# A change to a kernel

A Trainium2 kernel in Tile. Each change is traced through the code before it is run; then its result is given, and at the end why.

## The inputs

From the reference program:

~~~python
D_MODEL = 2048
BATCH = 1
SEQ = 256
DEPTH = 2
HEAD_DIM = 128
N_HEADS_TOTAL = D_MODEL // HEAD_DIM
N_FOX = N_HEADS_TOTAL // 2
N_DIFF = N_HEADS_TOTAL - N_FOX
FOX_WIDTH = N_FOX * HEAD_DIM
DIFF_WIDTH = N_DIFF * HEAD_DIM
MIX_WIDTH = FOX_WIDTH + DIFF_WIDTH
DIFF_QK_DIM = HEAD_DIM // 2
D_FF = 4 * D_MODEL
ROPE_THETA = 500000.0
ROT_DIM = DIFF_QK_DIM // 4
BLOCK_Q = 128
ALPHA = (2.0 * DEPTH) ** 0.25
BETA = (8.0 * DEPTH) ** -0.25
LN_EPS = 1e-5
RMS_EPS = 1e-5
ADA_SCALE = 0.5
_SIZES = [FOX_WIDTH, FOX_WIDTH, FOX_WIDTH, N_FOX, DIFF_WIDTH, DIFF_WIDTH, DIFF_WIDTH]
IN_COLS = sum(_SIZES)
_SPLITS = [int(v) for v in np.cumsum(_SIZES)[:-1]]
kernel_name = "hybrid_fox_diffattn_deepnorm_adaln"
_drawn_inputs = setup_inputs
def setup_inputs(seed: int = 0) -> dict:
    key = jax.random.key(seed)
    ks = jax.random.split(key, 20)
    f32 = jnp.float32
    x = jax.random.normal(ks[0], (BATCH, SEQ, D_MODEL), f32)
    c = jax.random.normal(ks[1], (BATCH, D_MODEL), f32)
    positions = jnp.broadcast_to(jnp.arange(SEQ, dtype=jnp.int32)[None, :], (BATCH, SEQ))
    w_ada = jax.random.normal(ks[2], (DEPTH, D_MODEL, 6 * D_MODEL), f32) * (ADA_SCALE * D_MODEL ** -0.5)
    b_ada = jax.random.normal(ks[3], (DEPTH, 6 * D_MODEL), f32) * 0.02
    col_scale = jnp.concatenate([
        jnp.ones((2 * FOX_WIDTH,), f32), jnp.full((FOX_WIDTH,), BETA, f32),
        jnp.ones((N_FOX + 2 * DIFF_WIDTH,), f32), jnp.full((DIFF_WIDTH,), BETA, f32)])
    w_in = jax.random.normal(ks[4], (DEPTH, D_MODEL, IN_COLS), f32) * (D_MODEL ** -0.5) * col_scale
    b_f = 2.0 + 0.5 * jax.random.normal(ks[5], (DEPTH, N_FOX), f32)
    lambda_q1 = jax.random.normal(ks[6], (DEPTH, DIFF_QK_DIM), f32) * 0.1
    lambda_k1 = jax.random.normal(ks[7], (DEPTH, DIFF_QK_DIM), f32) * 0.1
    lambda_q2 = jax.random.normal(ks[8], (DEPTH, DIFF_QK_DIM), f32) * 0.1
    lambda_k2 = jax.random.normal(ks[9], (DEPTH, DIFF_QK_DIM), f32) * 0.1
    subln_g = 1.0 + 0.02 * jax.random.normal(ks[10], (DEPTH, HEAD_DIM), f32)
    w_o = jax.random.normal(ks[11], (DEPTH, MIX_WIDTH, D_MODEL), f32) * (MIX_WIDTH ** -0.5) * BETA
    ln1_g = 1.0 + 0.02 * jax.random.normal(ks[12], (DEPTH, D_MODEL), f32)
    ln1_b = 0.02 * jax.random.normal(ks[13], (DEPTH, D_MODEL), f32)
    w_up = jax.random.normal(ks[14], (DEPTH, D_MODEL, D_FF), f32) * (D_MODEL ** -0.5)
    w_down = jax.random.normal(ks[15], (DEPTH, D_FF, D_MODEL), f32) * (D_FF ** -0.5) * BETA
    ln2_g = 1.0 + 0.02 * jax.random.normal(ks[16], (DEPTH, D_MODEL), f32)
    ln2_b = 0.02 * jax.random.normal(ks[17], (DEPTH, D_MODEL), f32)
    return {"x": x, "c": c, "positions": positions, "w_ada": w_ada, "b_ada": b_ada,
            "w_in": w_in, "b_f": b_f, "lambda_q1": lambda_q1, "lambda_k1": lambda_k1,
            "lambda_q2": lambda_q2, "lambda_k2": lambda_k2, "subln_g": subln_g,
            "w_o": w_o, "ln1_g": ln1_g, "ln1_b": ln1_b, "w_up": w_up, "w_down": w_down,
            "ln2_g": ln2_g, "ln2_b": ln2_b}
def setup_inputs(seed=0):
    import zlib
    import numpy as np
    out = dict(_drawn_inputs(seed))
    spreads = {}
    factors = {'b_f': 198.592,
     'lambda_q1': 39.584,
     'lambda_k1': 4.29,
     'lambda_q2': 7.972,
     'lambda_k2': 4.619,
     'subln_g': 8.0}
    for name, (base, spread) in spreads.items():
        noise = np.random.default_rng([zlib.crc32(name.encode()), seed]).standard_normal(out[name].shape)
        drawn = base * np.exp(spread * noise) if base else spread * noise
        out[name] = __import__('jax').numpy.asarray(drawn.astype(out[name].dtype))
    for name, factor in factors.items():
        out[name] = (out[name] * factor).astype(out[name].dtype)
    return out
~~~

## The kernel

This version passes the check below.

~~~python
import math
from contextlib import ExitStack
import numpy as np
import concourse.bass as bass
import concourse.tile as tile
from concourse import mybir
from concourse.masks import make_identity
from concourse._compat import with_exitstack
F32 = mybir.dt.float32
F32R = mybir.dt.float32r
I32 = mybir.dt.int32
AF = mybir.ActivationFunctionType
ALU = mybir.AluOpType
PSUM = bass.MemoryType.PSUM
P = 128
D = 2048
S = 256
NT = S // P
KT = D // P
DEPTH = 2
HD = 128
NF = 8
ND = 8
FW = NF * HD
DFF = 4 * D
GRP = 2048
ROT = 16
HALF = ROT // 2
THETA = 500000.0
ALPHA = (2.0 * DEPTH) ** 0.25
LN_EPS = 1e-5
RMS_EPS = 1e-5
BIG = 1e30
CW = 512
OFF_FQ, OFF_FK, OFF_FV = 0, FW, 2 * FW
OFF_FF = 3 * FW
OFF_DQ = OFF_FF
OFF_DK = OFF_DQ + FW
OFF_DV = OFF_DK + FW
RAW_BUFS = 7
W_BUFS = 3
G_BUFS = 10
E1_BUFS = 8
E2_BUFS = 5
PASSES = [(0, 4), (4, 8), (8, 12), (12, 16)]
SKIP = 2
AHEAD = 10
TAIL = (8, 12)
OTAIL = 8
HOLDS = {(0, 3): 6, (1, 0): 12, (1, 3): 12}
LEAD = 8
WAIT = ((50, 0), (40, 40))
GAP = 2
LATER = 2
PREP = 3
FSTART = 3
STEP = ((2, 2), (2, 2))
RATES = ((0.8, 0.8, 1.0, 0.6, 1.2), (1.1, 0.53, 0.64, 0.25))
def lambda_init(layer):
    return 0.8 - 0.6 * math.exp(-0.3 * layer)
def short(v, bits):
    m, e = math.frexp(v)
    return math.ldexp(float(round(m * 2**bits)), e - bits)
@with_exitstack
def decoder(ctx: ExitStack, tc: tile.TileContext, x, c, positions, w_ada_T, w_ada_G, b_ada, w_in, w_f, b_f,
            lambda_q1, lambda_k1, lambda_q2, lambda_k2, subln_g, w_o, ln1_g, ln1_b, w_up, w_down,
            ln2_g, ln2_b, out):
    nc = tc.nc
    const = ctx.enter_context(tc.tile_pool(name="const", bufs=1))
    big = ctx.enter_context(tc.tile_pool(name="big", bufs=1))
    wp = ctx.enter_context(tc.tile_pool(name="wp", bufs=1))
    gp = ctx.enter_context(tc.tile_pool(name="gp", bufs=1))
    sm = ctx.enter_context(tc.tile_pool(name="sm", bufs=2))
    psum = ctx.enter_context(tc.tile_pool(name="psum", bufs=4, space=PSUM))
    def bank():
        return psum.tile([P, 512], F32, tag="bank", name="bank", bufs=4)
    def mm():
        return psum.tile([P, 512], F32, tag="mm", name="mm", bufs=4)
    def g4(shape, name, dtype=F32):
        return gp.tile(shape, dtype, tag="g4", name=name, bufs=G_BUFS)
    def e1(shape, name, dtype=F32):
        return sm.tile(shape, dtype, tag="e1", name=name, bufs=E1_BUFS)
    def e2(shape, name):
        return sm.tile(shape, F32, tag="e2", name=name, bufs=E2_BUFS)
    crow = e1([KT, P], "crow")
    nc.sync.dma_start(crow, c.rearrange("b (a p) -> (b a) p", p=P))
    ident = const.tile([P, P], F32, name="ident")
    make_identity(nc, ident)
    pc = bank()
    nc.tensor.transpose(pc[:, 0:KT], crow, ident[0:KT, 0:KT])
    cact = const.tile([P, KT], F32, name="cact")
    nc.scalar.activation(cact, pc[:, 0:KT], AF.Silu)
    xacc = big.tile([P, NT, D], F32, name="xacc")
    one = const.tile([P, 1], F32, name="one")
    nc.vector.memset(one, 1.0)
    ones_r = const.tile([P, P], F32R, name="ones_r")
    nc.vector.memset(ones_r.bitcast(F32), 1.0)
    badaT = []
    def bias_T(l):
        r1 = e1([96, P], "r1")
        nc.sync.dma_start(r1, b_ada[l].rearrange("(a p) -> a p", p=P))
        pv = bank()
        nc.tensor.transpose(pv[:, 0:96], r1, ident[0:96, 0:96])
        bT = const.tile([P, 96], F32, name=f"badaT{l}")
        nc.vector.tensor_copy(bT, pv[:, 0:96])
        badaT.append(bT)
    def split_w(raw, a, b, into=None):
        if into is None:
            wh = wp.tile([P, a, b], F32R, tag="wh", name="wh", bufs=W_BUFS)
            wl = wp.tile([P, a, b], F32R, tag="wl", name="wl", bufs=W_BUFS)
        else:
            wh, wl = into
        nc.scalar.copy(wh, raw)
        nc.vector.tensor_sub(wl, raw, wh.bitcast(F32))
        return wh, wl
    def wload(src, a, b, into=None):
        raw = wp.tile([P, a, b], F32, tag="raw", name="raw", bufs=RAW_BUFS)
        nc.sync.dma_start(raw, src)
        return split_w(raw, a, b, into)
    def ada_add(acc, raw, kt, fresh):
        k = cact[:, kt:kt + 1]
        if fresh:
            nc.vector.tensor_scalar(acc, raw, k, None, ALU.mult)
        else:
            nc.vector.scalar_tensor_tensor(acc, raw, k, acc, ALU.mult, ALU.add)
    def ada_T(l, vec, kt0):
        acc = gp.tile([P, 2, CW], F32, tag="acc", name="acc", bufs=1)
        for kt in range(KT):
            raw = wp.tile([P, 2, CW], F32, tag="raw", name="rawa", bufs=RAW_BUFS)
            nc.sync.dma_start(raw, w_ada_T[l, vec // 3, kt0 // 4, kt])
            ada_add(acc, raw, kt, kt == 0)
            if kt < KT - 1:
                yield 1
        def finish():
            pss = []
            for i in range(2):
                ps = bank()
                for f in range(4):
                    nc.tensor.transpose(ps[:, f * P:(f + 1) * P], acc[:, i, f * P:(f + 1) * P], ident)
                pss.append(ps)
            yield
            for i, ps in enumerate(pss):
                red = sm.tile([P, 4], F32, tag="red", name="red")
                nc.vector.reduce_sum(red, ps.rearrange("p (f k) -> p f k", f=4), axis=mybir.AxisListType.X)
                s0 = (vec + i) * KT + kt0
                nc.vector.scalar_tensor_tensor(modT[l, vec + i][:, kt0:kt0 + 4], red, float(i),
                                               badaT[l][:, s0:s0 + 4], ALU.add, ALU.add)
        pending[(l, vec, kt0)] = [0, finish()]
        yield 1
    def ada_G(l, vec):
        gates[l, vec] = []
        for half in range(2):
            c0 = vec * D + half * 1024
            acc = gp.tile([P, 1024], F32, tag="acc", name="acc", bufs=1)
            nc.gpsimd.memset(acc, 0.0)
            nc.sync.dma_start(acc[0:1, :], b_ada[l:l + 1, c0:c0 + 1024])
            for kt in range(KT):
                raw = wp.tile([P, 1024], F32, tag="raw", name="rawa", bufs=RAW_BUFS)
                nc.sync.dma_start(raw, w_ada_G[l, vec // 3, half, kt])
                ada_add(acc, raw, kt, False)
                if kt < KT - 1:
                    yield 1
            hi, lo = split_w(acc.unsqueeze(1), 1, 1024)
            g = g4([P, 1024], f"gate{l}_{vec}_{half}")
            gates[l, vec].append(g)
            def finish(g=g, hi=hi, lo=lo):
                for q in range(2):
                    qs = slice(q * CW, (q + 1) * CW)
                    ps = bank()
                    nc.tensor.matmul(ps, lhsT=ones_r, rhs=hi[:, 0, qs], start=True, stop=False)
                    nc.tensor.matmul(ps, lhsT=ones_r, rhs=lo[:, 0, qs], start=False, stop=True)
                    nc.scalar.activation(g[:, qs], ps, AF.Identity, bias=one)
                yield
            pending[(l, vec, "gate", half)] = [0, finish()]
            yield 1
    modT = {}
    gates = {}
    ready = set()
    pending = {}
    side = []
    rate = [0.0, 0.0]
    later = []
    hold = [0]
    nop = lambda: None
    def want_mod(l, vec, kts=range(0, KT, 4)):
        for v in (vec, vec + 1):
            if (l, v) not in modT:
                modT[l, v] = const.tile([P, KT], F32, name=f"mod{l}_{v}")
        return [ada_T(l, vec, kt0) for kt0 in kts]
    def side_rate(per_block):
        rate[0] = per_block
    def settle(*keys):
        for k in list(keys or pending):
            while k in pending and (keys or pending[k][0] <= count[0]):
                if next(pending[k][1], keys) is keys:
                    del pending[k]
                    ready.add(k)
                elif not keys:
                    pending[k][0] = count[0] + LATER
                    break
    def side_pop():
        settle()
        try:
            return next(side[0])
        except StopIteration:
            side.pop(0)
            return 0
    def side_step():
        rate[1] += rate[0]
        while rate[1] >= 1.0 and side:
            rate[1] -= side_pop()
        if not side:
            rate[1] = 0.0
    def side_flush():
        while side:
            side_pop()
        settle(*pending)
    def gate_part(key, half):
        side_until(key + ("gate", half))
        return gates[key][half]
    def side_until(*keys):
        while True:
            settle(*keys)
            if all(k in ready for k in keys):
                break
            side_pop()
    tasks = []
    count = [0]
    def spawn(gen, after=0):
        tasks.append([count[0] + after, gen])
    def run_tasks(now=None):
        for t in list(tasks):
            if t[0] <= count[0] or now:
                try:
                    t[0] = count[0] + next(t[1])
                except StopIteration:
                    tasks.remove(t)
    def finish_tasks():
        while tasks:
            run_tasks(True)
    def block(src, a, b, into=None, quiet=False):
        count[0] += 1
        run_tasks()
        settle()
        if hold[0] > 0:
            hold[0] -= 1
        elif not quiet:
            side_step()
        if later:
            later.pop(0)()
        return wload(src, a, b, into)
    def mm3(o, hi, lo, wh, wl, start, stop):
        nc.tensor.matmul(o, lhsT=hi, rhs=wh, start=start, stop=False)
        nc.tensor.matmul(o, lhsT=hi, rhs=wl, start=False, stop=False)
        nc.tensor.matmul(o, lhsT=lo, rhs=wh, start=False, stop=stop)
    def proj(po, lhs, wrows, c0, kt0, kt1, first=True, last=True):
        for kb in range(kt0, kt1, 2):
            wh, wl = block(wrows(kb, c0), 2, CW)
            need_h(kb + AHEAD)
            for j in range(2):
                kt = kb + j
                for t in range(NT):
                    mm3(po[t], lhs(kt, 0, t), lhs(kt, 1, t), wh[:, j, :], wl[:, j, :],
                        first and kt == kt0, last and kt == kt1 - 1)
    def proj_T(po, hT, wrows, c0, kt0, kt1, first=True, last=True):
        for kb in range(kt0, kt1, 2):
            wh, wl = block(wrows(kb, c0), 2, CW)
            need_h(kb + AHEAD)
            for j in range(2):
                kt = kb + j
                for f in range(4):
                    cs = slice(f * P, (f + 1) * P)
                    o = po[f // 2][:, (f % 2) * S:(f % 2 + 1) * S]
                    nc.tensor.matmul(o, lhsT=wh[:, j, cs], rhs=hT[:, kt, 0, :],
                                     start=first and kt == kt0 and f % 2 == 0, stop=False)
                    nc.tensor.matmul(o, lhsT=wh[:, j, cs], rhs=hT[:, kt, 1, :], start=False, stop=False)
                    nc.tensor.matmul(o, lhsT=wl[:, j, cs], rhs=hT[:, kt, 0, :], start=False,
                                     stop=last and kt == kt1 - 1 and f % 2 == 1)
    def proj_tail(po, lhs, wrows, c0, kt0, kt1, done):
        room = big.tile([P, 4, 2, 2, CW], F32R, tag="hT", name="room")
        ws = []
        for i, kb in enumerate(range(kt0, kt1, 2)):
            ws.append(block(wrows(kb, c0), 2, CW, (room[:, i, 0], room[:, i, 1]) if i < 4 else None))
        for t in range(NT):
            for kt in range(kt0, kt1):
                wh, wl = ws[(kt - kt0) // 2]
                j = (kt - kt0) % 2
                mm3(po[t], lhs(kt, 0, t), lhs(kt, 1, t), wh[:, j, :], wl[:, j, :], False, kt == kt1 - 1)
            done(t)
    def blocks_of(w, first=0):
        return lambda kb, c0: w[c0 // CW, (first + kb) // 2]
    mask = const.tile([P, 2, P], F32, name="mask")
    tri = const.tile([P, 2, P], F32, name="tri")
    sel = const.tile([P, NF], F32, name="sel")
    FL = const.tile([P, S], F32R, name="FL")
    FG = const.tile([P, S], F32, name="FG")
    rowc = const.tile([4 * NF, 5], F32, name="rowc")
    mhalf = const.tile([P, 2], F32, name="mhalf")
    sinT = const.tile([P, NT, HALF], F32, name="sinT")
    cosT = const.tile([P, NT, HALF], F32, name="cosT")
    neglam = const.tile([P, DEPTH], F32, name="neglam")
    subg = const.tile([P, DEPTH], F32, name="subg")
    bfb = const.tile([P, DEPTH, NF], F32, name="bfb")
    lnT = const.tile([P, 4, DEPTH, KT], F32, name="lnT")
    def masks():
        nc.gpsimd.memset(mhalf, -0.5)
        nc.gpsimd.memset(mask, 0.0)
        nc.gpsimd.affine_select(out=mask[:, 1, :], in_=mask[:, 1, :], compare_op=ALU.is_ge, fill=BIG,
                                base=0, pattern=[[-1, P]], channel_multiplier=1)
        nc.gpsimd.memset(tri, 1.0)
        nc.gpsimd.affine_select(out=tri[:, 0, :], in_=tri[:, 0, :], compare_op=ALU.is_ge, fill=0.0,
                                base=0, pattern=[[1, P]], channel_multiplier=-1)
        nc.gpsimd.memset(sel, 0.0)
        nc.gpsimd.memset(FL.bitcast(F32), 0.0)
        nc.gpsimd.memset(FG, 0.0)
        for i in range(4):
            nc.gpsimd.affine_select(out=sel, in_=sel, compare_op=ALU.not_equal, fill=1.0, base=-NF * i,
                                    pattern=[[-1, NF]], channel_multiplier=1)
        nc.gpsimd.memset(rowc, 1.0)
        for i in range(4):
            for base, sign in ((-NF * i, 1), (NF * (i + 1) - 1, -1)):
                nc.gpsimd.affine_select(out=rowc[:, i:i + 1], in_=rowc[:, i:i + 1], compare_op=ALU.is_ge,
                                        fill=0.0, base=base, pattern=[[0, 1]], channel_multiplier=sign)
        nc.gpsimd.affine_select(out=rowc[:, 4:5], in_=rowc[:, 4:5], compare_op=ALU.is_ge, fill=0.0,
                                base=-2 * NF, pattern=[[0, 1]], channel_multiplier=1)
    def constants():
        pos_i = const.tile([P, NT], I32, name="pos_i")
        nc.sync.dma_start(pos_i, positions[0].rearrange("(t p) -> p t", p=P))
        yield
        pos_f = const.tile([P, NT], F32, name="pos_f")
        nc.vector.tensor_copy(pos_f, pos_i)
        inv_freq = np.float32(THETA) ** (-np.arange(0, ROT, 2, dtype=np.float32) / np.float32(ROT))
        shp = [P, NT, HALF]
        ang = const.tile(shp, F32, name="ang")
        for i in range(HALF):
            nc.vector.tensor_scalar(ang[:, :, i], pos_f, float(inv_freq[i]), None, ALU.mult)
        RND = 1.5 * 2.0**23
        turn = const.tile(shp, F32, name="turn")
        nc.vector.tensor_scalar(turn, ang, 1.0 / (2 * math.pi), None, ALU.mult)
        nc.vector.tensor_scalar(turn, turn, RND, None, ALU.add)
        nc.vector.tensor_scalar(turn, turn, -RND, None, ALU.add)
        th = const.tile(shp, F32, name="th")
        nc.vector.tensor_scalar(th, turn, RND * 2.0**11, None, ALU.add)
        nc.vector.tensor_scalar(th, th, -RND * 2.0**11, None, ALU.add)
        tl = const.tile(shp, F32, name="tl")
        nc.vector.tensor_sub(tl, turn, th)
        c1 = short(2 * math.pi, 11)
        c2 = short(2 * math.pi - c1, 11)
        c3 = 2 * math.pi - c1 - c2
        for part, coef in ((th, c1), (tl, c1), (th, c2), (tl, c2), (turn, c3)):
            nc.vector.scalar_tensor_tensor(ang, part, -coef, ang, ALU.mult, ALU.add)
        PI_IN = 3.1415925
        nc.vector.tensor_scalar(ang, ang, PI_IN, -PI_IN, ALU.min, ALU.max)
        nc.scalar.activation(sinT, ang, AF.Sin)
        nc.scalar.activation(cosT, ang, AF.Sin, scale=0.5)
        nc.vector.tensor_mul(cosT, cosT, cosT)
        nc.vector.tensor_scalar(cosT, cosT, -2.0, 1.0, ALU.mult, ALU.add)
        r2 = e1([P, P], "r2")
        for i, v in enumerate((ln1_g, ln1_b, ln2_g, ln2_b)):
            nc.sync.dma_start(r2[i * 32:(i + 1) * 32], v.rearrange("l (a p) -> (l a) p", p=P))
            yield
        pv = bank()
        nc.tensor.transpose(pv[:, 0:P], r2, ident)
        nc.vector.tensor_copy(lnT, pv[:, 0:P].rearrange("p (v l a) -> p v l a", v=4, l=DEPTH))
        nc.sync.dma_start(bfb, b_f.rearrange("(o l) n -> o l n", o=1).broadcast_to([P, DEPTH, NF]))
        yield
        nc.sync.dma_start(subg, subln_g.rearrange("l p -> p l"))
        yield
        dots = const.tile([P, 2, DEPTH], F32, name="dots")
        for i, (a, b) in enumerate(((lambda_q1, lambda_k1), (lambda_q2, lambda_k2))):
            ta = e1([P, DEPTH, 64], "ta")
            tb = e1([P, DEPTH, 64], "tb")
            for dst, v in ((ta, a), (tb, b)):
                nc.sync.dma_start(dst, v.rearrange("(o l) n -> o l n", o=1).broadcast_to([P, DEPTH, 64]))
                yield
            nc.vector.tensor_mul(ta, ta, tb)
            nc.vector.reduce_sum(dots[:, i, :], ta, axis=mybir.AxisListType.X)
        ex = const.tile([P, 2, DEPTH], F32, name="ex")
        nc.scalar.activation(ex, dots, AF.Exp)
        nc.vector.tensor_sub(neglam, ex[:, 1, :], ex[:, 0, :])
        for l in range(DEPTH):
            nc.vector.tensor_scalar(neglam[:, l:l + 1], neglam[:, l:l + 1], -lambda_init(l), None, ALU.add)
            nc.vector.tensor_scalar(subg[:, l:l + 1], subg[:, l:l + 1], 1.0 - lambda_init(l), None, ALU.mult)
        bias_T(1)
    h_steps = [None, KT, KT]
    def need_h(upto):
        while h_steps[1] < min(upto, h_steps[2]):
            h_steps[1] = next(h_steps[0])
    turned = {}
    def turn(k2):
        pt = bank().rearrange("p (a s) -> p a s", a=2)
        for j in range(2):
            for t in range(NT):
                nc.tensor.transpose(pt[:, j, t * P:(t + 1) * P],
                                    xacc[:, t, (k2 + j) * P:(k2 + j + 1) * P], ident)
        return pt
    def make_h(hT, A, B, kt0, kt1, coef=None):
        for k2 in range(kt0, kt1, 2):
            if coef is not None and k2 % 4 == 0:
                coef(k2)
            pt = turned.pop(k2) if k2 in turned else turn(k2)
            h32 = e2([P, 2, S], "h32")
            for j in range(2):
                kt = k2 + j
                nc.scalar.activation(h32[:, j, :], pt[:, j, :], AF.Identity,
                                     bias=B[:, kt:kt + 1], scale=A[:, kt:kt + 1])
            nc.vector.tensor_copy(hT[:, k2:k2 + 2, 0, :], h32)
            nc.vector.tensor_sub(hT[:, k2:k2 + 2, 1, :], h32, hT[:, k2:k2 + 2, 0, :].bitcast(F32))
            yield k2 + 2
    def add_gated(po, key, ch, stats, last, tiles=range(NT)):
        g = gate_part(key, ch // 2)[:, (ch % 2) * CW:(ch % 2 + 1) * CW]
        cs = slice(ch * CW, (ch + 1) * CW)
        for t in tiles:
            tmp = e2([P, CW], "tmp")
            nc.vector.tensor_mul(tmp, po[t], g)
            nc.vector.tensor_add(xacc[:, t, cs], xacc[:, t, cs], tmp)
            if last:
                nc.vector.bn_stats(stats[:, t, ch, :], xacc[:, t, cs])
    def row_stats(stats, t):
        mv = sm.tile([P, 2], F32, tag="mv", name="mv")
        nc.vector.bn_aggr(mv, stats[:, t])
        ve = sm.tile([P, 1], F32, tag="ve", name="ve")
        nc.vector.tensor_scalar(ve, mv[:, 1:2], LN_EPS, None, ALU.add)
        rs = sm.tile([P, 1], F32, tag="rs", name="rs")
        nc.gpsimd.tensor_tensor(rs, ve, mhalf[:, 0:1], ALU.pow)
        return mv[:, 0:1], rs
    def normalize(t, q, mean, rs):
        xs = xacc[:, t, q * CW:(q + 1) * CW]
        nc.vector.tensor_scalar(xs, xs, mean, rs, ALU.subtract, ALU.mult)
    def norm_first(stats):
        ms = row_stats(stats, 0)
        for q in range(4):
            normalize(0, q, *ms)
    def norm_h(stats, A, B, coef, key, end=KT):
        ms = [None] + [row_stats(stats, t) for t in range(1, NT)]
        hT = big.tile([P, KT, 2, S], F32R, tag="hT", name="hT")
        def steps():
            for q in range(4):
                for t in range(1, NT):
                    normalize(t, q, *ms[t])
                yield from make_h(hT, A, B, q * 4, q * 4 + 4, coef)
        h_steps[:] = [steps(), 0, end]
        hold[0] = HOLDS[key]
        need_h(AHEAD)
        return hT
    def affine_later(g, b):
        def piece(ch):
            cs = slice(ch * CW, (ch + 1) * CW)
            gb = e2([P, CW], "gb")
            nc.sync.dma_start(gb, g[:, cs].broadcast_to([P, CW]))
            bb = e2([P, CW], "bb")
            nc.sync.dma_start(bb, b[:, cs].broadcast_to([P, CW]))
            for t in range(NT):
                xs = xacc[:, t, cs]
                nc.vector.scalar_tensor_tensor(xs, xs, ALPHA, gb, ALU.mult, ALU.mult)
                nc.vector.scalar_tensor_tensor(xs, bb, ALPHA, xs, ALU.mult, ALU.add)
        pieces = [lambda ch=ch: piece(ch) for ch in range(4)]
        return pieces
    def do_later(pieces, wait=4, every=2):
        later.extend([nop] * wait)
        for p in pieces:
            later.extend([p] + [nop] * every)
    def final_rows():
        res = []
        for ch in range(4):
            cs = slice(ch * CW, (ch + 1) * CW)
            gb = g4([P, 2, CW], "gbf")
            nc.sync.dma_start(gb[:, 0, :], ln2_g[DEPTH - 1:DEPTH, cs].broadcast_to([P, CW]))
            nc.sync.dma_start(gb[:, 1, :], ln2_b[DEPTH - 1:DEPTH, cs].broadcast_to([P, CW]))
            res.append(gb)
        return res
    def final(stats, t, gbs):
        mean, rs = row_stats(stats, t)
        for ch in range(4):
            cs = slice(ch * CW, (ch + 1) * CW)
            xs = xacc[:, t, cs]
            nc.vector.scalar_tensor_tensor(xs, xs, mean, gbs[ch][:, 0, :], ALU.subtract, ALU.mult)
            nc.vector.scalar_tensor_tensor(xs, xs, rs, gbs[ch][:, 1, :], ALU.mult, ALU.add)
            nc.sync.dma_start(out[0, t * P:(t + 1) * P, cs], xs)
    def split_out(dst, kt, src):
        nc.scalar.copy(dst[:, kt, 0, :], src)
        nc.vector.tensor_sub(dst[:, kt, 1, :], src, dst[:, kt, 0, :].bitcast(F32))
    def heads_T(raw, name):
        oT = g4([P, 4, S], name)
        for h2 in range(0, 4, 2):
            pt = bank().rearrange("p (a s) -> p a s", a=2)
            for j in range(2):
                for t in range(NT):
                    nc.tensor.transpose(pt[:, j, t * P:(t + 1) * P],
                                        raw[:, t, (h2 + j) * HD:(h2 + j + 1) * HD], ident)
            nc.scalar.copy(oT[:, h2:h2 + 2, :], pt)
        return oT
    def softmax_rows(ps, qt):
        nk = (qt + 1) * P
        m = mask[:, 1, :] if qt == 0 else mask.rearrange("p a k -> p (a k)")
        s = e1([P, S], "s")[:, 0:nk]
        mn = sm.tile([P, 1], F32, tag="mn", name="mn", bufs=4)
        nc.vector.tensor_tensor_reduce(s, ps, m, 1.0, 3.0e38, ALU.add, ALU.min, mn)
        su = sm.tile([P, 1], F32, tag="su", name="su", bufs=4)
        nc.scalar.activation(s, s, AF.Exp, bias=mn, scale=-1.0, accum_out=su)
        rs = sm.tile([P, 1], F32, tag="rs4", name="rs", bufs=4)
        nc.vector.reciprocal(rs, su)
        return s, rs
    def probs_T(p0, p1):
        pt = bank()
        nc.tensor.transpose(pt[:, 0:P], p0, ident)
        nc.tensor.transpose(pt[:, P:2 * P], p1[:, 0:P], ident)
        nc.tensor.transpose(pt[:, 2 * P:3 * P], p1[:, P:2 * P], ident)
        pT = sm.tile([P, 3 * P], F32, tag="pT", name="pT", bufs=2)
        nc.scalar.copy(pT, pt[:, 0:3 * P])
        return pT
    def fox_head(h, qT, kT, V, FR, MX):
        j = h % 4
        ps = bank().rearrange("p (a s) -> p a s", a=2)
        pr = []
        for qt in range(NT):
            nk = (qt + 1) * P
            nc.tensor.matmul(ps[:, qt, 0:nk], lhsT=qT[:, j, qt * P:(qt + 1) * P], rhs=kT[:, j, 0:nk],
                             start=qt == 0, stop=False)
        for qt in range(NT):
            nk = (qt + 1) * P
            nc.tensor.matmul(ps[:, qt, 0:nk], lhsT=FL[:, qt * P:(qt + 1) * P], rhs=FR[:, j, 0:nk],
                             start=False, stop=qt == NT - 1)
        for qt in range(NT):
            p, rs = softmax_rows(ps[:, qt, 0:(qt + 1) * P], qt)
            nc.scalar.mul(p, p, rs)
            pr.append(p)
        yield GAP
        pT = probs_T(*pr)
        yield GAP
        po = bank()
        v = V[h // 4][:, :, (h % 4) * HD:(h % 4 + 1) * HD]
        nc.tensor.matmul(po[:, 0:S], lhsT=v[:, 0, :], rhs=pT[:, 0:S], start=True, stop=False)
        nc.tensor.matmul(po[:, P:S], lhsT=v[:, 1, :], rhs=pT[:, S:S + P], start=False, stop=True)
        split_out(MX, h, po[:, 0:S])
    def diff_head(l, h, qT, kT, V, MX):
        j = h % 4
        pss = [bank().rearrange("p (a s) -> p a s", a=2) for _ in range(2)]
        for qt in range(NT):
            nk = (qt + 1) * P
            for cc in range(2):
                rr = slice(cc * 64, cc * 64 + 64)
                nc.tensor.matmul(pss[cc][:, qt, 0:nk], lhsT=qT[rr, j, qt * P:(qt + 1) * P],
                                 rhs=kT[rr, j, 0:nk], start=True, stop=True)
        pr = []
        for qt in range(NT):
            nk = (qt + 1) * P
            p1, r1 = softmax_rows(pss[1][:, qt, 0:nk], qt)
            nc.vector.tensor_mul(r1, r1, neglam[:, l:l + 1])
            nc.scalar.mul(p1, p1, r1)
            p0, r0 = softmax_rows(pss[0][:, qt, 0:nk], qt)
            nc.vector.scalar_tensor_tensor(p0, p0, r0, p1, ALU.mult, ALU.add)
            pr.append(p0)
        yield GAP
        pT = probs_T(*pr)
        yield GAP
        po = bank()
        v = V[h // 4][:, :, (h % 4) * HD:(h % 4 + 1) * HD]
        nc.tensor.matmul(po[:, 0:P], lhsT=pT[:, 0:P], rhs=v[:, 0, :], start=True, stop=True)
        nc.tensor.matmul(po[:, P:S], lhsT=pT[:, P:S], rhs=v[:, 0, :], start=True, stop=False)
        nc.tensor.matmul(po[:, P:S], lhsT=pT[:, S:S + P], rhs=v[:, 1, :], start=False, stop=True)
        ms = sm.tile([P, NT], F32, tag="ms", name="ms")
        o = e1([P, NT, HD], "o")
        for qt in range(NT):
            nc.scalar.activation(o[:, qt, :], po[:, qt * P:(qt + 1) * P], AF.Square, accum_out=ms[:, qt:qt + 1])
        nc.vector.tensor_scalar(ms, ms, 1.0 / HD, RMS_EPS, ALU.mult, ALU.add)
        ri = sm.tile([P, NT], F32, tag="ri", name="ri")
        nc.gpsimd.tensor_tensor(ri, ms, mhalf, ALU.pow)
        for qt in range(NT):
            nc.scalar.mul(o[:, qt, :], po[:, qt * P:(qt + 1) * P], ri[:, qt:qt + 1])
        yield GAP
        pt = bank()
        for qt in range(NT):
            nc.tensor.transpose(pt[:, qt * P:(qt + 1) * P], o[:, qt, :], ident)
        nc.scalar.mul(MX[:, h, 0, :], pt[:, 0:S], subg[:, l:l + 1])
        nc.vector.scalar_tensor_tensor(MX[:, h, 1, :], pt[:, 0:S], subg[:, l:l + 1], MX[:, h, 0, :].bitcast(F32),
                                       ALU.mult, ALU.subtract)
    def rope(raw):
        v = raw.rearrange("p t (c d) -> p t c d", d=64)
        x1, x2 = v[:, :, :, 0:HALF], v[:, :, :, HALF:ROT]
        cb = cosT.unsqueeze(2).broadcast_to([P, NT, 8, HALF])
        sb = sinT.unsqueeze(2).broadcast_to([P, NT, 8, HALF])
        t = [e1([P, NT, 8, HALF], f"rope{i}") for i in range(4)]
        nc.vector.tensor_mul(t[0], x1, cb)
        nc.vector.tensor_mul(t[1], x2, sb)
        nc.vector.tensor_mul(t[2], x2, cb)
        nc.vector.tensor_mul(t[3], x1, sb)
        nc.vector.tensor_sub(x1, t[0], t[1])
        nc.vector.tensor_add(x2, t[2], t[3])
    def forget(l, hT):
        raw = wp.tile([P, KT, NF], F32, tag="raw", name="fraw", bufs=RAW_BUFS)
        nc.sync.dma_start(raw, w_f[l])
        wf = wp.tile([P, KT, 2 * NF], F32R, tag="wh", name="wf", bufs=W_BUFS)
        nc.scalar.copy(wf[:, :, 0:NF], raw)
        nc.vector.tensor_sub(wf[:, :, NF:2 * NF], raw, wf[:, :, 0:NF].bitcast(F32))
        pw = bank()
        for kt in range(KT):
            nc.tensor.matmul(pw[0:2 * NF], lhsT=wf[:, kt, :], rhs=hT[:, kt].rearrange("p a s -> p (a s)"),
                             start=kt == 0, stop=kt == KT - 1)
        zr = e2([2 * NF, 2, S], "zr")
        nc.scalar.copy(zr, pw[0:2 * NF].rearrange("p (a s) -> p a s", a=2))
        yield 1
        pf = bank()
        for t in range(NT):
            for a in range(2):
                nc.tensor.matmul(pf[:, t * NF:(t + 1) * NF], lhsT=zr[:, a, t * P:(t + 1) * P],
                                 rhs=sel[0:2 * NF, :], start=a == 0, stop=a == 1)
        shp = [P, NT, NF]
        z = sm.tile(shp, F32, tag="fz", name="z", bufs=1)
        nc.vector.tensor_add(z, pf[:, 0:NT * NF].rearrange("p (t n) -> p t n", t=NT),
                             bfb[:, l, :].unsqueeze(1).broadcast_to(shp))
        e = sm.tile(shp, F32, tag="fe", name="e", bufs=1)
        u = sm.tile(shp, F32, tag="fu", name="u", bufs=1)
        nc.vector.scalar_tensor_tensor(e, z, -1.0, z, ALU.mult, ALU.min)
        nc.scalar.activation(e, e, AF.Exp)
        nc.vector.tensor_scalar(u, e, 1.0, None, ALU.add)
        lf = sm.tile([P, NT, 4, NF], F32, tag="fl", name="lf", bufs=1)
        nc.scalar.activation(lf[:, :, 0, :], u, AF.Ln)
        nc.vector.tensor_scalar(u, u, -1.0, None, ALU.add)
        nc.vector.tensor_sub(e, e, u)
        nc.vector.tensor_add(e, e, lf[:, :, 0, :])
        nc.vector.tensor_scalar(z, z, 0.0, None, ALU.min)
        for i in range(4):
            nc.vector.tensor_sub(lf[:, :, i, :], z, e)
        R = 4 * NF
        yield 2
        pcum = bank()
        nc.tensor.matmul(pcum[0:R, 0:S], lhsT=lf[:, 0].rearrange("p a n -> p (a n)"),
                         rhs=tri.rearrange("p a k -> p (a k)"), start=True, stop=False)
        nc.tensor.matmul(pcum[0:R, P:S], lhsT=lf[:, 1].rearrange("p a n -> p (a n)"),
                         rhs=tri[:, 0, :], start=False, stop=True)
        fh = e1([R, S], "fh", F32R)
        nc.scalar.copy(fh, pcum[0:R, 0:S])
        fl = e1([R, S], "fl")
        nc.vector.tensor_sub(fl, pcum[0:R, 0:S], fh.bitcast(F32))
        tA = e1([R, S], "tA")
        nc.vector.tensor_scalar(tA, fh.bitcast(F32), rowc[:, 0:1], -1.0, ALU.mult, ALU.mult)
        tB = e1([R, S], "tB")
        nc.vector.tensor_scalar(tB, fl, rowc[:, 1:2], rowc[:, 4:5], ALU.mult, ALU.subtract)
        nc.vector.tensor_sub(FL[0:R], tA, tB)
        nc.vector.tensor_scalar(tA, fh.bitcast(F32), rowc[:, 2:3], rowc[:, 0:1], ALU.mult, ALU.add)
        nc.vector.tensor_scalar(tB, fl, rowc[:, 3:4], rowc[:, 1:2], ALU.mult, ALU.add)
        nc.vector.tensor_add(FG[0:R], tA, tB)
    def mixer(l, hT, gate_key, stats, passes, done):
        wr = blocks_of(w_in[l])
        def lhs(kt, part, t):
            return hT[:, kt, part, t * P:(t + 1) * P]
        cols = ([(f"dv{i}", OFF_DV + i * CW, None) for i in range(2)]
                + [(f"d{n}{g}", o + g * CW, s) for g in range(2)
                   for n, o, s in (("q", OFF_DQ, -float(HD // 2) ** -0.5), ("k", OFF_DK, None))]
                + [(f"fv{i}", OFF_FV + i * CW, None) for i in range(2)]
                + [(f"f{n}{g}", o + g * CW, s) for g in range(2)
                   for n, o, s in (("q", OFF_FQ, -float(HD) ** -0.5), ("k", OFF_FK, None))])
        where = {name: (c0, s) for name, c0, s in cols}
        part = {}
        early = None
        if len(passes) > 1:
            early = big.tile([P, 4, NT, CW], F32, tag="hm", name="early", bufs=2)
        def slot(name):
            if early is not None and name in ("dq0", "dk0", "dq1", "dk1"):
                return early[:, ("dq0", "dk0", "dq1", "dk1").index(name)]
            return g4([P, NT, CW], name)
        def chunk(name, kt0=None, kt1=None, hold=False):
            if kt0 is None:
                kt0, kt1 = (passes[-1][0] if name in part or name in held else 0), KT
            c0, scale = where[name]
            fresh = name not in held
            po = [mm() for _ in range(NT)] if fresh else held.pop(name)
            if name in ("fq0", "fk0", "fq1", "fk1"):
                proj_T(po, hT, wr, c0, kt0, kt1, fresh, not hold)
            else:
                proj(po, lhs, wr, c0, kt0, kt1, fresh, not hold)
            if hold:
                held[name] = po
                return None
            if name not in part:
                r = part[name] = slot(name)
                for t in range(NT):
                    if scale is None:
                        nc.scalar.copy(r[:, t, :], po[t])
                    else:
                        nc.scalar.mul(r[:, t, :], po[t], scale)
            else:
                r = part[name]
                for t in range(NT):
                    if scale is None:
                        nc.vector.tensor_add(r[:, t, :], po[t], r[:, t, :])
                    else:
                        nc.vector.scalar_tensor_tensor(r[:, t, :], po[t], scale, r[:, t, :], ALU.mult, ALU.add)
            return r
        held = {}
        names = [name for name, _, _ in cols[:len(cols) - SKIP]]
        for i, (kt0, kt1, before) in enumerate(passes):
            before()
            if i < len(passes) - 1:
                first = list(held)
                rest = [n for n in names if n not in held]
                tail = rest[-2:] if i < len(passes) - 2 else names[:2]
                for name in first + [n for n in rest if n not in tail] + tail:
                    chunk(name, kt0, kt1, name in tail)
        side_rate(RATES[l][0])
        V = [chunk(f"dv{i}") for i in range(2)]
        need_h(KT)
        spawn(forget(l, hT))
        def prep(raw, name, res):
            rope(raw)
            yield PREP
            res.append(heads_T(raw, name))
        def pair(g):
            qk = []
            for n in ("q", "k"):
                raw = chunk(f"d{n}{g}")
                spawn(prep(raw, f"d{n}T", qk))
                run_tasks()
            return qk
        def diff_later(h, qk, V):
            yield from diff_head(l, h, *qk, V, MXd)
        def fox_later(h, qk, V, FR):
            yield from fox_head(h, *qk, V, FR[0], MXf)
        def fr_later(g, res):
            FR = g4([P, 4, S], "FR", F32R)
            nc.vector.tensor_mul(FR, FG.unsqueeze(1).broadcast_to([P, 4, S]),
                                 sel[:, g * 4:g * 4 + 4].unsqueeze(2).broadcast_to([P, 4, S]))
            res.append(FR)
            yield 0
        MXd = MXf = None
        for g in range(2):
            qk = pair(g)
            if g == 0:
                MXd = big.tile([P, 8, 2, S], F32R, tag="hm", name="MXd", bufs=2)
            side_rate(RATES[l][1])
            for i in range(4):
                spawn(diff_later(g * 4 + i, qk, V), PREP + 1 + i * STEP[0][g])
        V = [chunk(f"fv{i}") for i in range(2)]
        for g in range(2):
            FR = []
            qk = [chunk(f"f{n}{g}").rearrange("p t (h s) -> p (t h) s", h=2) for n in ("q", "k")]
            spawn(fr_later(g, FR))
            if g == 0:
                MXf = big.tile([P, 8, 2, S], F32R, tag="hm", name="MXf", bufs=2)
            for i in range(4):
                spawn(fox_later(g * 4 + i, qk, V, FR), FSTART + i * STEP[1][g])
        def lhs_o(kt, part, t):
            return (MXf if kt < 8 else MXd)[:, kt % 8, part, t * P:(t + 1) * P]
        side_rate(RATES[l][2])
        wo = blocks_of(w_o[l])
        def finish(ch, po, t):
            add_gated(po, gate_key, ch, stats, True, [t])
            done(t)
        for chs in ((0, 1), (2,), (3,)):
            pos = [[mm() for _ in range(NT)] for _ in chs]
            final_ch = chs == (3,)
            for kt0 in (8, 0):
                if kt0 == 0:
                    finish_tasks()
                for ch, po in zip(chs, pos):
                    end = kt0 + 8 - (OTAIL if final_ch and kt0 == 0 else 0)
                    proj(po, lhs_o, wo, ch * CW, kt0, end, kt0 == 8, kt0 == 0 and not final_ch)
            if final_ch:
                proj_tail(pos[0], lhs_o, wo, 3 * CW, 8 - OTAIL, 8, lambda t: finish(3, pos[0], t))
            else:
                for ch, po in zip(chs, pos):
                    add_gated(po, gate_key, ch, stats, True)
    def mlp(l, hT, gate_key, stats, done, halves, pieces):
        wu = blocks_of(w_up[l])
        def up(c0, kt0, kt1):
            pu = [mm(), mm(), bank(), bank()]
            for kb in range(kt0, kt1, 2):
                wh, wl = block(wu(kb, c0), 2, CW)
                need_h(kb + AHEAD)
                for j in range(2):
                    kt = kb + j
                    for f in range(4):
                        cs = slice(f * P, (f + 1) * P)
                        nc.tensor.matmul(pu[f], lhsT=wh[:, j, cs], rhs=hT[:, kt].rearrange("p a s -> p (a s)"),
                                         start=kt == kt0, stop=False)
                        nc.tensor.matmul(pu[f][:, 0:S], lhsT=wl[:, j, cs], rhs=hT[:, kt, 0, :],
                                         start=False, stop=kt == kt1 - 1)
            return pu
        def up_narrow(c0, kt0, kt1):
            pu = [mm() for _ in range(2)]
            proj_T(pu, hT, wu, c0, kt0, kt1)
            return [p.rearrange("p (f s) -> p f s", f=2) for p in pu]
        def up_out(pu, Hs, fs, part=None):
            for f2 in range(0, 4, 2):
                t2 = e2([P, 2, S], "t2")
                if part is None:
                    for i in range(2):
                        nc.scalar.copy(t2[:, i, :], pu[f2 + i][:, S:2 * S])
                        nc.vector.tensor_add(t2[:, i, :], pu[f2 + i][:, 0:S], t2[:, i, :])
                else:
                    nc.vector.tensor_add(t2, pu[f2 // 2], part[:, f2:f2 + 2, :])
                nc.scalar.activation(t2, t2, AF.Relu)
                nc.scalar.activation(t2, t2, AF.Square)
                H = Hs[fs // 2]
                f0 = (fs % 2) * 4 + f2
                nc.scalar.copy(H[:, f0:f0 + 2, 0, :], t2)
                nc.vector.tensor_sub(H[:, f0:f0 + 2, 1, :], t2, H[:, f0:f0 + 2, 0, :].bitcast(F32))
        ysum = []
        parts = {}
        NG = DFF // GRP
        for g in range(NG):
            Hs = [big.tile([P, 8, 2, S], F32R, tag="hm", name="Hs", bufs=2) for _ in range(2)]
            sets = range(GRP // CW)
            if g == 0 and halves is not None:
                for fs in range(LEAD):
                    part = g4([P, 4, S], "part")
                    for i, p in enumerate(up_narrow(fs * CW, 0, 8)):
                        nc.scalar.copy(part[:, 2 * i:2 * i + 2, :], p)
                    parts[fs] = part
                halves()
                side_rate(RATES[l][3])
                do_later(pieces, WAIT[1][0])
            elif g == 0:
                do_later(pieces, WAIT[1][1])
            if g == NG - 1:
                for ch in range(4):
                    for t in range(NT):
                        later.extend([nop, lambda ch=ch, t=t: add_gated(
                            {t: ysum[ch][:, t, :]}, gate_key, ch, stats, False, [t]), nop])
            for fs in sets:
                c0 = g * GRP + fs * CW
                early = parts.pop(c0 // CW, None)
                up_out(up(c0, 0, KT) if early is None else up_narrow(c0, 8, KT), Hs, fs, early)
            def lhs(kt, part, t):
                return Hs[kt // 8][:, kt % 8, part, t * P:(t + 1) * P]
            wd = blocks_of(w_down[l], g * GRP // P)
            last = g == NG - 1
            for ch in range(4):
                po = [mm() for _ in range(NT)]
                tail = last and ch == 3
                proj(po, lhs, wd, ch * CW, 0, KT - TAIL[l] if tail else KT, True, not tail)
                if tail:
                    def finish(t):
                        add_gated(po, gate_key, ch, stats, True, [t])
                        done(t)
                    proj_tail(po, lhs, wd, ch * CW, KT - TAIL[l], KT, finish)
                elif last:
                    add_gated(po, gate_key, ch, stats, True)
                elif g == 0:
                    y = g4([P, NT, CW], "ysum")
                    for t in range(NT):
                        nc.scalar.copy(y[:, t, :], po[t])
                    ysum.append(y)
                else:
                    for t in range(NT):
                        nc.vector.tensor_add(ysum[ch][:, t, :], po[t], ysum[ch][:, t, :])
    def coeffs(l, vec, ln):
        ll, i = ln
        g, b = lnT[:, i, ll, :], lnT[:, i + 1, ll, :]
        A = sm.tile([P, KT], F32, tag="A", name="A")
        B = sm.tile([P, KT], F32, tag="B", name="B")
        def coef(k0):
            side_until((l, vec, k0))
            ks = slice(k0, k0 + 4)
            nc.vector.tensor_mul(A[:, ks], g[:, ks], modT[l, vec + 1][:, ks])
            nc.vector.tensor_mul(B[:, ks], b[:, ks], modT[l, vec + 1][:, ks])
            nc.vector.tensor_add(B[:, ks], B[:, ks], modT[l, vec][:, ks])
        return A, B, coef, (l, vec)
    def new_stats():
        return sm.tile([P, NT, 4, 6], F32, tag="stats", name="stats")
    hT = big.tile([P, KT, 2, S], F32R, tag="hT", name="hT")
    def x_rows(a, b):
        for t in range(NT):
            nc.sync.dma_start(xacc[:, t, a * P:b * P], x[0, t * P:(t + 1) * P, a * P:b * P])
        yield (b - a) / 4
    def alpha_x(t, a, b):
        nc.scalar.mul(xacc[:, t, a * P:b * P], xacc[:, t, a * P:b * P], ALPHA)
    def first_pass(i):
        a, b = PASSES[i]
        if i == 0:
            side.extend(want_mod(0, 0, [a]))
            for _ in range(3):
                side_pop()
            for _ in x_rows(a, b):
                pass
            bias_T(0)
            masks()
            for k2 in range(a, b, 2):
                turned[k2] = turn(k2)
        side_flush()
        h_steps[:] = [make_h(hT, modT[0, 1], modT[0, 0], a, b), a, b]
        need_h(a + AHEAD)
        for t in range(NT):
            later.extend([nop, nop, nop, nop, lambda t=t: alpha_x(t, a, b)])
        if i == 0:
            rest = constants()
            for _ in range(12):
                later.append(lambda: next(rest, None))
        if i + 1 < len(PASSES):
            n = PASSES[i + 1]
            side.extend([x_rows(*n)] + want_mod(0, 0, [n[0]]))
            side_rate(4.5 * (n[1] - n[0]) / ((12 - SKIP) * (b - a) / 2))
        else:
            side.append(ada_G(0, 2))
            side.extend(want_mod(0, 3))
    for l in range(DEPTH):
        stats = new_stats()
        if l == 0:
            passes = [(a, b, lambda i=i: first_pass(i)) for i, (a, b) in enumerate(PASSES)]
        else:
            side.extend(want_mod(l, 3))
            hT = norm_h(old, *coeffs(l, 0, (l - 1, 2)))
            do_later(affine_later(ln2_g[l - 1:l], ln2_b[l - 1:l]), WAIT[0][0])
            passes = [(0, KT, nop)]
        mixer(l, hT, (l, 2), stats, passes, lambda t: norm_first(stats) if t == 0 else None)
        early_up = l == 0
        hT = norm_h(stats, *coeffs(l, 3, (l, 0)), 8 if early_up else KT)
        def halves():
            h_steps[2] = KT
            need_h(8 + AHEAD)
        old = new_stats()
        if l + 1 < DEPTH:
            side.extend([ada_G(l, 5)] + want_mod(l + 1, 0) + [ada_G(l + 1, 2)])
            after = lambda t: norm_first(old) if t == 0 else None
        else:
            side.append(ada_G(l, 5))
            rows = []
            def after(t):
                if t == 0:
                    rows.extend(final_rows())
                final(old, t, rows)
        side_rate(RATES[l][4 if early_up else 3])
        mlp(l, hT, (l, 5), old, after, halves if early_up else None, affine_later(ln1_g[l:l + 1], ln1_b[l:l + 1]))
_INS = ["x", "c", "positions", "w_ada_T", "w_ada_G", "b_ada", "w_in", "w_f", "b_f", "lambda_q1", "lambda_k1",
        "lambda_q2", "lambda_k2", "subln_g", "w_o", "ln1_g", "ln1_b", "w_up", "w_down", "ln2_g", "ln2_b"]
def _blocks(w):
    l, k, n = w.shape
    return w.reshape(l, k // 256, 2, P, n // CW, CW).transpose(0, 4, 1, 3, 2, 5)
def _laid_out(inputs):
    t = dict(inputs)
    a = t.pop("w_ada")
    a = a.reshape(DEPTH, KT, P, 2, 3, D)
    t["w_ada_T"] = a[:, :, :, :, 0:2].reshape(DEPTH, KT, P, 2, 2, 4, CW).transpose(0, 3, 5, 1, 2, 4, 6)
    t["w_ada_G"] = a[:, :, :, :, 2].reshape(DEPTH, KT, P, 2, 2, D // 2).transpose(0, 3, 4, 1, 2, 5)
    w = t["w_in"]
    t["w_f"] = w[:, :, OFF_FF:OFF_FF + NF].reshape(DEPTH, KT, P, NF).transpose(0, 2, 1, 3)
    t["w_in"] = _blocks(np.concatenate([w[:, :, :OFF_FF], w[:, :, OFF_FF + NF:]], axis=2))
    for name in ("w_o", "w_up", "w_down"):
        t[name] = _blocks(t[name])
    return t
def kernel(**inputs):
    import concourse.bacc as bacc
    from concourse.bass_utils import run_bass_kernel_spmd
    nc = bacc.Bacc("TRN2", target_bir_lowering=False, num_devices=1)
    arrays, args = {}, []
    inputs = _laid_out(inputs)
    for name in _INS:
        a = np.ascontiguousarray(inputs[name])
        arrays[f"in_{name}_dram"] = a
        args.append(nc.dram_tensor(f"in_{name}_dram", a.shape, mybir.dt.from_np(a.dtype),
                                   kind="ExternalInput").ap())
    args.append(nc.dram_tensor("out_0_dram", (1, S, D), F32, kind="ExternalOutput").ap())
    with tile.TileContext(nc) as tc:
        decoder(tc, *args)
    r = run_bass_kernel_spmd(nc, [arrays], core_ids=[0])
    return r.results[0]["out_0_dram"]
~~~

## The check

Each version is built for the chip and then run in the instruction-level simulator with its race detector on. The run must end, and the outputs must be finite and agree with the reference within bounds. A version can fail by a data race, a semaphore race, a deadlock, NaN or inf, wrong values, a read of memory that it has not written, or a refusal by the build. The simulator fills memory that was never written with NaN and refuses most reads of bytes that still belong to an earlier tile. Tile gives a tile its slot at its first write; tiles of one tag take their slots in the order in which the code first writes them, while other ready work may be reordered; a deadlock over slots is found when the kernel is built.

## Change 1, to the kernel above

~~~diff
--- before.py
+++ after.py
@@ -518,8 +518,7 @@
             nc.tensor.matmul(ps[:, qt, 0:nk], lhsT=qT[:, j, qt * P:(qt + 1) * P], rhs=kT[:, j, 0:nk],
                              start=qt == 0, stop=False)
         for qt in range(NT):
-            nk = (qt + 1) * P
-            nc.tensor.matmul(ps[:, qt, 0:nk], lhsT=FL[:, qt * P:(qt + 1) * P], rhs=FR[:, j, 0:nk],
+            nc.tensor.matmul(ps[:, qt, :], lhsT=FL[:, qt * P:(qt + 1) * P], rhs=FR[:, j, :],
                              start=False, stop=qt == NT - 1)
         for qt in range(NT):
             p, rs = softmax_rows(ps[:, qt, 0:(qt + 1) * P], qt)
@@ -535,20 +534,20 @@
         split_out(MX, h, po[:, 0:S])
     def diff_head(l, h, qT, kT, V, MX):
         j = h % 4
-        pss = [bank().rearrange("p (a s) -> p a s", a=2) for _ in range(2)]
-        for qt in range(NT):
+        pss = [bank() for _ in range(2)]
+        sc = {}
+        for qt, cc in ((0, 0), (0, 1), (1, 0), (1, 1)):
             nk = (qt + 1) * P
-            for cc in range(2):
-                rr = slice(cc * 64, cc * 64 + 64)
-                nc.tensor.matmul(pss[cc][:, qt, 0:nk], lhsT=qT[rr, j, qt * P:(qt + 1) * P],
-                                 rhs=kT[rr, j, 0:nk], start=True, stop=True)
+            rr = slice(cc * 64, cc * 64 + 64)
+            sc[cc, qt] = pss[(cc + qt) % 2][:, qt * P:qt * P + nk]
+            nc.tensor.matmul(sc[cc, qt], lhsT=qT[rr, j, qt * P:(qt + 1) * P], rhs=kT[rr, j, 0:nk],
+                             start=qt == 0, stop=qt == 1)
         pr = []
         for qt in range(NT):
-            nk = (qt + 1) * P
-            p1, r1 = softmax_rows(pss[1][:, qt, 0:nk], qt)
+            p1, r1 = softmax_rows(sc[1, qt], qt)
             nc.vector.tensor_mul(r1, r1, neglam[:, l:l + 1])
             nc.scalar.mul(p1, p1, r1)
-            p0, r0 = softmax_rows(pss[0][:, qt, 0:nk], qt)
+            p0, r0 = softmax_rows(sc[0, qt], qt)
             nc.vector.scalar_tensor_tensor(p0, p0, r0, p1, ALU.mult, ALU.add)
             pr.append(p0)
         yield GAP
~~~

### Trace

1. The hunks in order.
- `fox_head`, second loop: `nk` is dropped. The forget matmul now writes `ps[:, qt, :]` (256 columns) from `FR[:, j, :]`. Only qt=0 changes, from 128 to 256 columns. One tile of tag `bank`.
- `diff_head`, score matmuls: two plain [128, 512] tiles of tag `bank`, a new map `sc`, bank index `(cc + qt) % 2`, columns `qt*P : qt*P+nk`, flags `start=qt == 0, stop=qt == 1`. Operands `qT[rr]` and `kT[rr]` are as before.
- `diff_head`, softmax loop: reads `sc[1, qt]` and `sc[0, qt]`; `nk` is dropped there.

2. Fox scores by hand. `ps` is viewed [128, 2, 256], so qt=0 owns columns 0:256 and qt=1 owns 256:512.
- M1: qt=0, columns 0:128, start. All 128 partitions are written, so the bits of the whole bank clear, then 0:128 are set.
- M2: qt=1, columns 256:512, no start. Bits are clear, so it overwrites and sets them.
- M3: qt=0, columns 0:256, no start. It adds on 0:128 and meets clear bits on 128:256.
- M4: qt=1, columns 256:512, adds, stop.

Does M3 add onto stale data in 128:256? The Trainium skill, "PSUM — Partial Sum Buffer", states that a matmul without the first flag adds where the bit is set and overwrites where it is clear, column by column. M1 cleared 128:256 and nothing set them, so M3 overwrites there and uses no old PSUM bytes.

3. Are the extra columns read, and is the wider operand written? `softmax_rows(ps[:, qt, 0:(qt + 1) * P], qt)` takes 0:128 for qt=0, so 128:256 stay unread and 0:128 hold the same sum as before. `fr_later` writes all of `FR` in `nc.vector.tensor_mul(FR, FG..., sel...)` over [P, 4, S], and qt=1 already reads `FR[:, j, 0:256]`. The moving size is 256, under 512, inside one bank. The same float32r operands at 256 columns are the qt=1 form. The fox hunk holds no fault.

4. Diff scores by hand, the same for every h from 0 to 7 (j = h % 4).
- A: qt=0, cc=0, `pss[0]`, columns 0:128, rows 0:64, start.
- B: qt=0, cc=1, `pss[1]`, columns 0:128, rows 64:128, start.
- C: qt=1, cc=0, `pss[(0+1)%2]` = `pss[1]`, columns 128:384, rows 0:64, no start, stop.
- D: qt=1, cc=1, `pss[(1+1)%2]` = `pss[0]`, columns 128:384, rows 64:128, no start, stop.

The last column is 384, within 512.

5. Do the written-bits give right sums? In `pss[0]`, A clears the bank on all four quadrants (the output has 128 partitions) and sets 0:128. D writes 128:384 on clear bits and overwrites. `pss[1]` behaves alike with B then C. The columns of the two writers are disjoint, and only the first matmul in each bank carries start. If the writes do not overlap in time, each `sc[cc, qt]` holds the plain product.

6. Does the softmax read the right regions? `sc[1, 0]` is `pss[1][:, 0:128]`, written by B from rows 64:128. `sc[0, 0]` comes from A, `sc[1, 1]` is `pss[0][:, 128:384]` from D, and `sc[0, 1]` comes from C. Widths are 128 and 256, matching the `nk` that `softmax_rows` forms itself and the mask shapes. No line left in that loop uses the dropped `nk`. The component-to-`neglam` pairing is unchanged.

7. Which row tiles write which bank? The Trainium skill, "TensorE: Matmul & The Clock Gate", states that the row position comes from the start partition of `lhsT` and `rhs`, and that matmuls on different row groups run concurrently, starting about 4 ns apart. `rr = slice(cc * 64, cc * 64 + 64)` puts cc=0 at row 0 and cc=1 at row 64. Before, `pss[cc]` tied each bank to one row tile: A and C shared `pss[0]`, B and D shared `pss[1]`. Now `pss[1]` takes B (row 64) and then C (row 0), and `pss[0]` takes A (row 0) and then D (row 64).

8. Does anything hold C back until B has finished? B and C are neighbours in the TensorE queue as written. C reads `qT[0:64]` and `kT[0:64]`, both complete before A, since A reads the same tiles written by `heads_T`. C's bank is already allocated by B's write. No printed line puts a wait between them, and the columns are disjoint, so no data dependency joins them either. Tile gives two TensorE instructions on one bank queue order only. Matmuls start and end in program order, but that does not keep B's writes from overlapping C's. C follows A in its own row tile, while A and B, both 128 columns wide, run side by side, so B ends only just after A.

9. Is such an overlap a fault? The Trainium skill, "PSUM — Partial Sum Buffer", states that different row tiles may not access one bank at the same time, that software must synchronise them, and that two such writes into one bank and quadrant raised the collision error at four or more fp32 columns. B and C both write partitions 0:128 of `pss[1]`, with 128 and 256 columns; different addresses in one bank and quadrant still collide. A and D form a second pair in `pss[0]`, with two instructions between them and no semaphore between them either. The missing ordering does not depend on the schedule: it is present in each of the 8 heads of both layers, first in head 0 of layer 0.

10. Readers against writers. The first reader, `tensor_tensor_reduce` on `sc[1, 0]`, touches `pss[1]`, which C also writes. That is a same-bank pair of two engines inside one tile, and Tile serialises it. In program order C precedes the read, so the read waits for C and no cycle forms. This wait covers VectorE only and does nothing for B against C.

11. Slots and space. `diff_head` still takes two `bank` tiles, first written by A and B in that order, and both are last read in the same softmax loop before `yield GAP`. With `bufs=4` the demand is unchanged, so no new slot cycle arises. No SBUF tile is added and no instruction is added or removed.

12. Weighing. The fox widening is closed by M1's start and by the read of 0:128 only. The diff values, indices and written-bits are right. What remains is the pair of TensorE writes from different row tiles into one PSUM bank with no wait between them. The builder's treatment of the new start and stop pairing is not in the printed lines and is left aside. A pass would need the check to count queue order as enough. The forecast is a PSUM bank conflict, reported as a data race in the first differential head.

Verdict before the run: it fails with a data race (chance of passing: 22 in 100).

### Result

The version failed with a data race.

~~~text
PsumBankConflict: PSUM bank conflict (core 0): PE WRITE(bank_2266) and the earlier PE WRITE(bank_2266) both use PSUM bank 2, partitions 0-31, and nothing orders them: the earlier instruction is PE instruction #1104 and engine PE is only synchronized with PE instructions through #1088. PSUM collision: two Tensor Engine matmuls from different row tiles (stationary operands at SBUF partitions 64 and 0, tiling mode 64x128) write the same PSUM bank quadrant (partitions 0-127 and 0-127) without ordering. The PE array runs different row tiles of one tiling mode concurrently; on trn2 this is NRT error 1004 (PSUM_COLLISION) at 4 or more fp32 columns per matmul and silently wrong sums at 1-2 columns.
Prior Instruction I-2268 :  PE Matmult out=[dt.float32@bank_2266_set:[[512, 128], [1, 128]]] in=[dt.float32@dkT_2231_set+65536:[[1024, 64], [1, 128]], dt.float32@dqT_2164_set+65536:[[1024, 64], [1, 128]]] start_tensor_calc=True stop_tensor_calc=False tile_size=(64, 128) tile_position=(64, 0) 
Current Instruction I-2269 :  PE Matmult out=[dt.float32@bank_2266_set+128:[[512, 128], [1, 256]]] in=[dt.float32@dkT_2231_set:[[1024, 64], [1, 256]], dt.float32@dqT_2164_set+128:[[1024, 64], [1, 128]]] start_tensor_calc=False stop_tensor_calc=True tile_size=(64, 128) tile_position=(0, 0)  update:S[PE_49]+=3
~~~

## Trying a fix

Step 9 found it. The message's I-2268 is B (row 64, columns 0:128) and I-2269 is C (row 0, columns 128:384), both writing bank_2266, which is `pss[1]`. The index `(cc + qt) % 2` brings them together; this repair gives each row tile its own bank.

~~~diff
--- before.py
+++ after.py
@@ -540,5 +540,5 @@
             nk = (qt + 1) * P
             rr = slice(cc * 64, cc * 64 + 64)
-            sc[cc, qt] = pss[(cc + qt) % 2][:, qt * P:qt * P + nk]
+            sc[cc, qt] = pss[cc][:, qt * P:qt * P + nk]
             nc.tensor.matmul(sc[cc, qt], lhsT=qT[rr, j, qt * P:(qt + 1) * P], rhs=kT[rr, j, 0:nk],
                              start=qt == 0, stop=qt == 1)
~~~

With `pss[cc]`, A and C share one bank from row 0, and B and D share the other from row 64, so queue order is enough within each bank. The packed columns 0:128 and 128:384 stay disjoint: the start clears the bits and the qt=1 matmul overwrites. Tile and slot counts do not change. The small risk left is a fault that the first report hid, such as the check's handling of the start and stop pairing, which the fox scores already use. Chance of passing: 94 in 100.

The patched version stopped with an error in the simulator.

~~~text
RuntimeError: I-3100: start=False matmul into bank_3097 accumulates into some of its elements and overwrites others (their has_written bits differ): an earlier matmul of the group wrote a different footprint
~~~

### A second try, on top of the first

The first fault is gone: its message does not return, and a second one that it hid now shows. The message names I-3100, a start=False matmul into bank_3097 that would add to some elements and overwrite others. The line that fits, likely the third matmul of `fox_head`, is M3. M1 starts the bank and sets columns 0:128, M2 sets 256:512, and M3, widened by the change to `ps[:, qt, :]`, meets set bits on 0:128 and clear bits on 128:256. Step 2 recounted this mixture rightly, but step 3 wrongly saw no fault in it; the check refuses it. A repair can give both qt=0 writes one footprint. Widening the score matmul to 256 columns does so and keeps the wide forget matmul. The differential qt=1 writes meet clear bits only.

~~~diff
--- before.py
+++ after.py
@@ -515,6 +515,5 @@
         pr = []
         for qt in range(NT):
-            nk = (qt + 1) * P
-            nc.tensor.matmul(ps[:, qt, 0:nk], lhsT=qT[:, j, qt * P:(qt + 1) * P], rhs=kT[:, j, 0:nk],
+            nc.tensor.matmul(ps[:, qt, :], lhsT=qT[:, j, qt * P:(qt + 1) * P], rhs=kT[:, j, :],
                              start=qt == 0, stop=False)
         for qt in range(NT):
~~~

M1 now sets 0:256 and M2 sets 256:512, so M3 and M4 each add on exactly the columns set before. `kT[:, j, :]` is fully written by `chunk`, and qt=1 already reads all 256 columns. The added sums in 128:256 stay unread, since `softmax_rows` takes 0:128 for qt=0. No tile is added and both matmuls stay in one bank. A further hidden fault is the remaining risk, and it is small. Chance of passing: 95 in 100.

The patched version passed the check.

The pass confirms that one row tile per bank closes the conflict, and that 256-column score and forget matmuls satisfy the footprint check (not run on a chip). It does not prove either patched line alone. The first try cures the bank conflict without added waits; a wait between the writes of the two row tiles would also have ordered them, so a bank for each row tile was not the only possible repair. The second try brings the footprints into line for the check, and the scores that are read do not depend on it. The patched version gives up the alternating bank index and computes 128 more score columns for qt=0, which nobody reads. The packed columns and the wide forget matmul stay.

## Why change 1 failed

The rule is the one that step 9 takes from the page "PSUM — Partial Sum Buffer": different row tiles may not write one PSUM bank at once, disjoint columns or not, and software must order them. In the passing kernel `pss[cc]` protected these matmuls, since each bank had one row tile. A chip can be harmed by the conflict: the same page reports error 1004 at four or more fp32 columns, and these matmuls write 128 and 256 (not run on a chip).

The second fault breaks another rule of the check: as the matmuls of `fox_head` are written, one without start must find the written-bits of its whole output alike. In the passing kernel both qt=0 matmuls of `fox_head` used `0:nk`, one footprint. By the page's element-by-element rule, a chip would add on 0:128 and overwrite on 128:256, which is not read, so this mixture alone would leave the scores right there.

The trace in hindsight. Steps 7 to 9 decided the first failure. Step 3 is false where it says that the fox hunk holds no fault: its written-bits arithmetic is right, but the check refuses this matmul, which adds to some elements and overwrites others. Step 12 repeats the slip by calling the widening closed. Of the doubts left in step 12, the first run settles that queue order does not count as ordering across row tiles, and the patched version, which keeps the start and stop pairing of `diff_head`, shows that the build and the check accept it. The second pair in step 9, A and D, was not named by the message; the patched version does not have it. The placing in head 0 of layer 0 is likely, but the message names no head.

To carry over. When a change reassigns the PSUM banks of matmuls, or moves the SBUF partitions at which their operands start, list the row tile of every writer of each bank. Two row tiles in one bank and quadrant without a wait can collide even on disjoint columns. When it changes the columns of one matmul of a group written like those of `fox_head`, also see that every matmul of the group without start finds the written-bits of its whole output alike, since the check refuses a mixture there.
